# A change to a kernel

A Trainium2 kernel in raw Bass. Each change is traced through the code before it is run; then its result is given, and at the end why.

## The inputs

From the reference program:

~~~python
D_MODEL = 1024
BATCH = 1
SEQ = 256
DEPTH = 1
HEAD_DIM = 64
SB_HEADS = 8
DIL_GROUPS = ((128, 1), (512, 4), (2048, 16))
DIL_HEADS_PER_GROUP = 4
N_DIL_GROUPS = len(DIL_GROUPS)
DIL_HEADS = DIL_HEADS_PER_GROUP * N_DIL_GROUPS
SB_WIDTH = SB_HEADS * HEAD_DIM
DIL_WIDTH = DIL_HEADS * HEAD_DIM
DIL_OUT_WIDTH = DIL_HEADS_PER_GROUP * HEAD_DIM
IN_COLS = 3 * SB_WIDTH + 3 * DIL_WIDTH + 2 * D_MODEL
Q_BLOCK = 128
ROPE_THETA = 10000.0
PEER_HEADS = 8
PEER_NKEYS = 128
PEER_EXPERTS = PEER_NKEYS * PEER_NKEYS
PEER_QDIM = 256
PEER_HALF = PEER_QDIM // 2
PEER_TOPK = 16
PEER_TOKEN_CHUNK = 128
N_MOD = 6
EPS = 1e-6
PLE_DIM = 256
SGU_CHUNK = 128
SGU_GROUPS = 8
SGU_WIDTH = D_MODEL
SGU_GROUP_DIM = SGU_WIDTH // SGU_GROUPS
ATT_HEADS = 16
ATT_WIDTH = ATT_HEADS * HEAD_DIM
MOBA_BLOCK = 256
MOBA_TOPK = 3
Q_CHUNK = 64
REL_BUCKETS = 32
REL_MAX_DIST = 1024
D_FF = 4 * D_MODEL
SPLITS = (SGU_WIDTH, SGU_WIDTH, ATT_WIDTH, ATT_WIDTH, ATT_WIDTH, D_MODEL, D_MODEL)
def setup_inputs(seed=0):
    out = dict(first_inputs(seed))
    for name, value in second_inputs(seed + 1).items():
        if name != "x":
            out[name + "_2"] = value
    return out
def setup_inputs(seed=0):
    import zlib
    import numpy as np
    out = dict(_drawn_inputs(seed))
    spreads = {}
    factors = {'b_ada': 5.446,
     'g_mix': 8.0,
     'g_ffn': 6.124,
     'ln_v_g_2': 4.943,
     'ln_v_b_2': 8.0,
     'norm_ple_g_2': 26.278}
    for name, (base, spread) in spreads.items():
        noise = np.random.default_rng([zlib.crc32(name.encode()), seed]).standard_normal(out[name].shape)
        drawn = base * np.exp(spread * noise) if base else spread * noise
        out[name] = __import__('jax').numpy.asarray(drawn.astype(out[name].dtype))
    for name, factor in factors.items():
        out[name] = (out[name] * factor).astype(out[name].dtype)
    return out
~~~

## The kernel

This version passes the check below. Parts that the changes do not touch are left out, as marked.

~~~python
from contextlib import ExitStack
import numpy as np
import concourse.bass as bass
from concourse import mybir
F32 = mybir.dt.float32
U32 = mybir.dt.uint32
ALU = mybir.AluOpType
ACT = mybir.ActivationFunctionType
AX = mybir.AxisListType
P = 128
T, D = 256, 1024
TT, KC = T // P, D // P
# ... lines 13 to 18 left out
NH, NK, TOPK = 8, 128, 16
NU = TT * NH
DFF = 4096
AH = 16
NBUCK = 32
PLE = 256
EPS = 1e-6
SCALE = HD ** -0.5
# ... lines 27 to 39 stand in the diff
FIRST = list(STICKS)
FIRST += [("sv", j) for j in range(SB_PAIRS)]
# ... lines 42 to 60 left out
for n in range(LEAD + QUARTERS):
    if turn_here > NH * TOPK or n % 16 == 15 and n // 16 < SPREAD:
        TURN_AT.append(None)
    else:
        TURN_AT.append(turn_here)
# ... lines 66 to 75 stand in the diff
def late_gates(phase):
    return [(("lga", "lgb")[n % 2], n // 2) for n in range(4 * (phase + 1), 4 * (phase + 2))]
# ... lines 78 to 95 left out
    TURNS += len(turns_here)
assert TURNS == NH * TOPK + 1
# ... lines 98 to 104 stand in the diff
loads, held = [0] * (PAIRS + len(GUESTS) // 2), [None] * PAIRS
order = list(range(PAIRS))
# ... lines 107 to 113 stand in the diff
        p = SLOT[KEPT[pair[0]]][0] // 2
        order.append(p)
    elif pair[0] in GUESTS:
        p = PAIRS + GUESTS.index(pair[0]) // 2
        loads[p] += 1
    else:
        if pair[0] == ("lga", 0):
            order = [0]
        p = order.pop(0)
        if pair[0] not in KEPT.values():
            order.append(p)
# ... lines 125 to 134 left out
        self.sem, self.n, self.reg, self.per, self.at = sem, 0, None, 0, 0
# ... lines 136 to 141 left out
        self.reg, self.per, self.at = reg, per, self.n
# ... lines 143 to 145 left out
def build(nc, A, K, out):
    with ExitStack() as ctx:
# ... lines 148 to 151 left out
        idents = sb("ident", [P, 4 * HALF])
        ident, swap, twice = idents[:, 0:P], idents[:, HALF:HALF + P], idents[:, P + HALF:P + 2 * HALF]
        ones = sb("ones", [P, P])
# ... lines 155 to 158 left out
        tmp = sb("tmp", [P, KC, T])
# ... lines 160 to 163 left out
        ring = sb("ring", [P, RING, KC, P])
# ... lines 165 to 177 left out
        arena = sb("arena", [P, ARENA])
        carved = [0]
        def carve(*shape, dt=F32):
            n = int(np.prod(shape))
            ap = arena[:, carved[0]:carved[0] + n]
            carved[0] += n
            assert carved[0] <= ARENA, carved[0]
            if dt is not F32:
                ap = ap.bitcast(dt)
            if len(shape) == 2:
                ap = ap.rearrange("p (a b) -> p a b", b=shape[1])
            elif len(shape) == 3:
                ap = ap.rearrange("p (a b c) -> p a b c", b=shape[1], c=shape[2])
            return ap
        at_gate = carved[0]
# ... lines 193 to 195 left out
        at_dil = carved[0]
# ... lines 197 to 199 left out
        mark = carved[0]
        zm, ez, sp = carve(2, 512), carve(2, 512), carve(2, 512)
        carved[0] = mark
# ... lines 203 to 208 left out
        carved[0] = SECOND_END
        raw = tmp[:, 0:4, :].rearrange("p (a s) t -> p a s t", s=2)
        rope_a, rope_b = tmp[:, 4:6, :], tmp[:, 6:8, :]
        swapped = merged[:, 4:8, :].rearrange("p (a s) t -> p a s t", s=2)
        at_rows = carved[0]
# ... lines 214 to 220 stand in the diff
        qT = carve(4, P)
        s16 = carve(2, TOPK)
        i16 = carve(2, TOPK, dt=U32)
        i16f = carve(2, TOPK)
        cand, cand_w = carve(TOPK, TOPK), carve(TOPK * TOPK)
        carved[0] -= TOPK * TOPK
        hot = carve(2 * TOPK, TOPK)
        pos = carve(TOPK, dt=U32)
# ... lines 229 to 240 stand in the diff
        sub = arena[:, at_gate:at_gate + 3 * 2 * NK].rearrange("p (a b n) -> p a b n", a=3, b=2)
        squares = tmp[:, 0:4, :].rearrange("p a t -> p (a t)").rearrange("p (c t) -> p c t", t=P)
# ... lines 243 to 245 left out
        row_slots = [own_rows[:, n, :] for n in range(OWN)]
        row_slots += [b[:, :, :].rearrange("p c t -> p (c t)") for b in (tmp, merged)]
        row_slots += [ring[:, n:n + 2, :, :].rearrange("p s c n -> p (s c n)") for n in range(0, VR, 2)]
        ada_slots = [arena[:, lo:lo + KC * 512].rearrange("p (b k) -> p b k", k=D)
                     for lo in (at_rows, at_rows + KC * 512, at_gate, at_dil)]
        c_tanh = hT[:, 0:4, :].rearrange("p c t -> p (c t)")
        shift_cols = cand.rearrange("p a b -> p (a b)").rearrange("p (h t) -> p h t", t=P)
        at_attention, at_second = at_rows, at_gate + 3 * 2 * NK
# ... lines 254 to 260 stand in the diff
        v_att = carve(TT, D)
        at_ff = carved[0]
        s0, p0 = carve(2, 512), carve(2, 512)
        q2T = carve(KC, P)
        qk_tok = carve(2, 512)
        carved[0] = at_ff
# ... lines 267 to 269 left out
        soft_neg, soft_sum, soft_inv = carve(2, 4), carve(AH), carve(AH)
        assert carved[0] <= at_attention, carved[0]
        carved[0] = at_attention
        rel1 = carve(AH, T)
        s1, p1 = carve(2, 1024), carve(2, 1024)
        y_b = qk_tok.rearrange("p a n -> p (a n)")
        ple = sgu_v, tmp[:, 4:8, :].rearrange("p a t -> p (a t)")
# ... lines 277 to 280 left out
        sguT = tmp[:, 0:4, :].rearrange("p a t -> p (a t)").rearrange("p (c t) -> p c t", t=P)
# ... lines 282 to 289 left out
        ps["S0"], ps["S1"] = wide[:, 0:512], wide[:, 512:1024]
# ... lines 291 to 303 left out
        ada_used, mod_ready, c_in = sem("ada_used"), sem("mod_ready"), sem("c_in")
# ... lines 305 to 316 left out
        dotted, v_used, y_high = sem("dotted"), sem("v_used"), sem("y_high")
        act_arg, act_tanh, wgt_ready, diag_ready = sem("act_arg"), sem("act_tanh"), sem("wgt_ready"), sem("diag_ready")
        w_used = sem("w_used")
        tables_in, mask_in, sgu_ready = sem("tables_in"), sem("mask_in"), sem("sgu_ready")
        diag2_ready, vec_a_in, vec_b_in = sem("diag2_ready"), sem("vec_a_in"), sem("vec_b_in")
# ... lines 322 to 330 left out
        rel1_in = sem("rel1_in")
# ... lines 332 to 345 left out
        def emptied(name):
            bank, n = use[name]
            return free[bank], n + 1
# ... lines 349 to 356 left out
        def down_row(n):
            return row_slots[ROW_SLOT[n][0]][:, D:2 * D]
# ... lines 359 to 367 left out
        def _(pe):
            mm = nc.tensor.matmul
            projections = [0]
            def claim(bank, name):
                n = claims[bank]
                claims[bank] += 1
                use[name] = (bank, n)
                if n > 0:
                    pe.wait_ge(free[bank], n)
                return ps[bank]
# ... lines 378 to 380 left out
            def finish(m, name):
                m.then_inc(done[use[name][0]], 1)
# ... lines 383 to 551 left out
            def tile_norm(bank, name, nth):
                b = claim(bank, name)
                for c in range(KC):
                    pe.wait_ge(sq_ready, KC * nth + c + 1)
                    m = mm(b[:, 0:P], ones[:, :], squares[:, c, :], start=c == 0, stop=c == KC - 1)
                finish(m, name)
            def norm_part(c):
                pe.wait_ge(sq_ready, c + 1)
                m = mm(ps["SA"][:, 0:P], ones[:, :], squares[:, c, :], start=c == 0, stop=c == KC - 1)
                if c == KC - 1:
                    finish(m, ("norm2", 0))
            def turn_rows(t, half, b):
                bank = claim(b, ("rows", t, half))
# ... lines 565 to 568 left out
                finish(m, ("rows", t, half))
            def query(u, half):
                t, h = divmod(u, NH)
                name = (f"q{u}", half)
                bank = claim_m(name) if u < NH + 2 else claim("SA", name)
                w = tile(name)
                for c in range(KC):
                    if u in (1, NH) and half == 0:
                        pe.wait_ge(*row_block_there(t, c))
                    m = mm(bank[:, 0:P], w[:, c, :], hT[:, c, tile_tok(t)], start=c == 0, stop=c == KC - 1)
                finish(m, (f"q{u}", half))
            def scores(u):
                bank = claim("OT", ("sub", u))
                for half in range(2):
                    pe.wait_ge(*emptied((f"q{u}", half)))
                    m = mm(bank[:, half * NK:(half + 1) * NK], qT[:, 2 * (u % 2) + half, :],
                           keysT[:, 2 * head_of(u) + half, :], start=True, stop=True)
                finish(m, ("sub", u))
            def first_query(half, c):
                w = tile(("q0", half))
                pe.wait_ge(gain_ready, c + 1)
                m = mm(ps[f"T{half}"][:, 0:P + 1], w[:, c, :], gained[:, c, :], start=c == 0, stop=c == KC - 1)
                if c == KC - 1:
                    finish(m, ("q0", half))
            def half_scores(half):
                name = ("sub", 0, half)
                bank = claim(("OT", "S1")[half], name)
                pe.wait_ge(*emptied(("q0", half)))
                mm(bank[:, NK:2 * NK], shift_cols[:, half, :], keysT[:, half, :], start=True, stop=True)
                finish(mm(bank[:, 0:NK], qT[:, half, :], keysT[:, half, :], start=True, stop=True), name)
            def accumulate(n):
                t, at = divmod(n, NH * TOPK)
                first, last = at == 0, at == NH * TOPK - 1
                if first:
                    claim("T0", ("y", t, 0))
                    claim("T1", ("y", t, 1))
# ... lines 605 to 611 stand in the diff
                bottom = mm(ps["T1"][high, :], d[high, :], row[high, 0:512], start=first, stop=last)
                if last:
                    finish(top, ("y", t, 0))
                    finish(bottom, ("y", t, 1))
                    pe.wait_ge(*produced(("y", t, 1)))
                    pe.sem_inc(v_used, 1)
                else:
                    bottom.then_inc(v_used, 1)
            def exchange(t):
                bank = claim("SA", ("high", t))
                pe.wait_ge(y_high, 2 * t + 2)
                finish(mm(bank, swap, products[t][:, 512:1024], start=True, stop=True), ("high", t))
            def turn_x(t, half):
                bank = claim(("S0", "S1")[half], ("xrows", t, half))
# ... lines 626 to 629 left out
                finish(m, ("xrows", t, half))
            def spread_gt2(half):
                bank = claim(("S0", "S1")[half], ("gt2", half))
# ... lines 633 to 638 stand in the diff
            pe.wait_ge(squares_ready, 1)
            for c in range(KC // 2):
                m = mm(bank[:, 0:T], ones[:, :], tmp[:, c, :], start=c == 0, stop=c == KC // 2 - 1)
            finish(m, "norm1")
# ... lines 643 to 718 left out
            def beside(phase, k):
# ... lines 720 to 751 left out
                elif at in ((5, 9), (5, 11)):
                    turn_rows(1, (k - 9) // 2, ("SA", "S0")[(k - 9) // 2])
                elif at in ((5, 13), (5, 14)):
                    turn_x(0, k - 13)
                elif at in ((6, 2), (6, 3)):
# ... lines 757 to 762 stand in the diff
                    if k in (5, 7):
                        query(phase + 3, (k - 5) // 2)
# ... lines 765 to 773 left out
            def turn(t, name, sources):
                bank = claim(turned(t, turns[0]), name)
# ... lines 776 to 778 left out
                finish(m, name)
# ... lines 780 to 782 left out
            def quarter(t, n, bank, left, first, last, name):
                w = tile((f"w{t}", n)).rearrange("p c n -> p (c n)").rearrange("p (c n) -> p c n", n=512)
                for c in range(2):
                    m = mm(bank, left[c], w[:, c, :], start=first and c == 0, stop=last and c == 1)
                if last:
                    finish(m, name)
# ... lines 789 to 793 left out
            def last_half(number):
                for name, lo, hi in LAST[1][1:]:
                    bank = claim_m((name, 1))
                    for q in range(4):
                        w = tile(("w1", number + q)).rearrange("p c n -> p (c n)").rearrange("p (c n) -> p c n", n=512)
                        for c in range(2):
                            m = mm(bank[:, 0:hi - lo], h_b[:, 2 * q + c, :], w[:, c, lo - 512:hi - 512],
                                   start=q + c == 0, stop=q + c == 4)
                    finish(m, (name, 1))
            def second_scores(t, a):
# ... lines 804 to 806 left out
                banks = claim("S0", ("s", t, a, 0)), claim("S1", ("s", t, a, 1))
# ... lines 808 to 814 left out
            def second_probs(t, a):
                s = (s0, s1)[t][:, a % 2, :]
# ... lines 817 to 819 left out
            def second_out(t, a):
                p = (p0, p1)[t][:, a % 2, :]
                bank = claim("SA", ("o", t, a))
# ... lines 823 to 828 left out
                for g in range(2):
                    for jj in range(2):
                        i, h = 2 * g + jj, 2 * jj + g
                        at = a * 256 + h * HD
                        for keys in range(t + 1):
                            n = i * (t + 1) + keys
                            for lo in (0, HALF):
                                m = mm(bank[lo:lo + HALF, h * HD:(h + 1) * HD], p[:, n * P + lo:n * P + lo + HALF],
                                       v_att[:, keys, at:at + HD], start=keys == 0, stop=keys == t)
                finish(m, ("o", t, a))
            def mix(t, half):
                bank = claim("SA", ("mix", t, half))
# ... lines 841 to 843 left out
                for n in range(4):
                    g = 4 * half + n
                    m = mm(bank[:, n * P:(n + 1) * P], sguT[:, g, :], sgu_v[:, g * P:(g + 1) * P], start=True, stop=True)
                finish(m, ("mix", t, half))
            def pieces(t, w, q):
# ... lines 849 to 860 left out
                    second_probs(t, w - 6)
                elif at in ((8, 0), (9, 0), (10, 0), (11, 0)):
# ... lines 863 to 868 stand in the diff
                    turn(t, ("mT", t, half), halves(y_b, half))
                elif at in ((16, 2), (17, 0)):
# ... lines 871 to 960 left out
        def _(eng):
            eng.dma_start(vecT[:, :], K["vecT"]).then_inc(vec_in, 16)
            eng.dma_start(xT[:, :, :].rearrange("p c t -> p (c t)"), A["x"]).then_inc(x_in, 16)
            eng.dma_start(silu_row, A["c"].partition_broadcast(P)).then_inc(c_in, 16)
# ... lines 965 to 981 left out
            def first_tiles(lo, hi):
                for name in FIRST[lo:hi:2]:
# ... lines 984 to 986 left out
                    if name in GUESTS:
                        eng.wait_ge(ada_used, 16 + 4 * (7 if slot - RING < 4 else 8))
# ... lines 989 to 993 left out
                    eng.dma_start(to, src).then_inc(tile_in[slot // 2], 16)
            def free_slot(name, slot):
                held = BEFORE[name]
                if name[0] in ("w0", "w1") and slot < VR and held[0] not in ("w0", "w1"):
                    eng.wait_ge(*row_taken(landings[OWN + LENT + slot // 2][-1]))
                elif held is None:
                    return
                elif held[0] in ("w0", "w1") and isinstance(quarter_done[held], int):
                    eng.wait_ge(w_used, quarter_done[held])
                elif held[0] in ("w0", "w1"):
                    eng.wait_ge(*produced(quarter_done[held]))
                else:
                    eng.wait_ge(*produced(last_use(held)))
            def first_blocks(c):
                for s in range(2):
                    eng.dma_start(ada_slots[c // 2][:, 2 * (c % 2) + s, :], w_ada_v[:, KC * s + c, :]).then_inc(first_in[s][c], 16)
# ... lines 1010 to 1017 left out
            for dst, n in ((tri, "tri"), (stick_neg, "stick_neg")):
                eng.dma_start(dst, K[n]).then_inc(const_in, 16)
            for dst, n in ((cosT, "cos"), (sinT, "sin"), (dil_neg, "dil_neg"), (iota, "iota")):
                eng.dma_start(dst, K[n]).then_inc(const2_in, 16)
            eng.dma_start(idents[:, :], K["ident"]).then_inc(ident_in, 16)
            eng.dma_start(keysT[:, :, :].rearrange("p a b -> p (a b)"), A["peer_keys"]).then_inc(key_in, 16)
            first_tiles(12, FIRST.index(("q9", 0)))
            eng.wait_ge(*produced(("out1", KC - 1)))
            eng.wait_ge(*row_block_there(1, KC - 1))
# ... lines 1027 to 1036 stand in the diff
            first_tiles(ALONE + 4, len(FIRST))
            eng.wait_ge(o_ready, 2)
            eng.dma_start(out[0, tile_tok(1), 512:1024], o_tok[:, 512:1024]).then_inc(out_done, 16)
        @block.gpsimd
        def _(pool):
            nc.gpsimd.memset(ones[:, :], 1.0).then_inc(setup_done, 1)
# ... lines 1043 to 1051 left out
            def gather(n):
                u, k = divmod(n, TOPK)
                s, _, held = ROW_SLOT[n]
                if s == OWN and held is None:
# ... lines 1056 to 1059 left out
                elif s < OWN:
                    for name in GUESTS[2 * s:2 * s + 2]:
                        pool.wait_ge(*produced(last_use(name)))
                elif s >= OWN + LENT:
                    for slot in (2 * (s - OWN - LENT), 2 * (s - OWN - LENT) + 1):
                        name = [name for name in FIRST[:SHARED] if SLOT[name][0] == slot][-1]
                        pool.wait_ge(*produced(last_use(name)))
                pool.indirect_dma_start(row_slots[s], None, A["peer_uv"],
# ... lines 1068 to 1076 left out
        def _(act):
            st = Steps(act_step)
            F = nc.scalar.activation
            def copy(name, dst, width=T):
                act.wait_ge(*produced(name))
                F(dst, ps[use[name][0]][:, 0:width], ACT.Copy).then_inc(released(name), 1)
            def own():
                act.wait_ge(st.sem, st.now())
            def stick_soft0(g):
# ... lines 1086 to 1088 left out
                F(ez[:, g, :], ez[:, g, :], ACT.Exp, scale=-1.0).then_inc(st.tick(), 1)
                own()
                F(ez[:, g, :], ez[:, g, :], ACT.Ln, bias=ones[:, 0:1]).then_inc(stick_ln, 1)
# ... lines 1092 to 1098 left out
            def stick_old(g):
                act.wait_ge(*produced(("score1k0", g)))
                F(zm[:, 0, :], ps["S0"], ACT.Copy, scale=SCALE).then_inc(free["S0"], 1)
            def stick_soft1(g):
# ... lines 1103 to 1106 left out
                F(ez, ez, ACT.Exp, scale=-1.0).then_inc(st.tick(), 1)
                own()
                F(ez, ez, ACT.Ln, bias=ones[:, 0:1]).then_inc(stick_ln, 1)
# ... lines 1110 to 1117 left out
            def dil_scale(t, i, h):
                n = (384, 768)[t]
                act.wait_ge(dil_inv, 4 * t + 2 * i + h + 1)
                F(sd[:, h, 0:n], sd[:, h, 0:n], ACT.Copy, scale=dil_rcp[:, h:h + 1]).then_inc(dil_p, 1)
            def dil_take(t, i):
                act.wait_ge(*produced((f"dilo{t}", i)))
                F(odl[:, i, tile_tok(t)], ps["OT"][:, 0:P], ACT.Copy).then_inc(free["OT"], 1)
            def turned0(i, h):
                copy(("turn0", i, h), pt[:, h, 0:384], 384)
            def turned1(i, h):
                for part in range(2):
                    copy(("turn1", i, h, part), pt[:, h, 384 * part:384 * (part + 1)], 384)
            def tile_squares(t, c):
                F(squares[:, c, :], xT[:, c, tile_tok(t)], ACT.Square).then_inc(sq_ready, 1)
            def tile_root(name, t):
                act.wait_ge(*produced(name))
                F(rt[:, tile_tok(t)], ps[use[name][0]][:, 0:P], ACT.Sqrt, bias=eps, scale=1.0 / D)\
                    .then_inc(released(name), 1)
            def tile_shift(t):
                for c in range(KC if t == 1 else KC // 2):
                    if c % 4 == 0:
                        act.wait_ge(scaled, KC + 2 * t + c // 4 + 1)
                    F(hT[:, c, tile_tok(t)], squares[:, c, :], ACT.Identity, bias=mod[3][:, c:c + 1],
                      scale=gain2[:, c:c + 1] if t == 1 else 1.0).then_inc(h_norm2, 1)
            def query_take(u, half):
                copy((f"q{u}", half), qT[:, 2 * (u % 2) + half, :], P)
            def score_take(u):
                act.wait_ge(*produced(("sub", u)))
                F(sub[:, u % 3].rearrange("p a n -> p (a n)"), ps["OT"][:, 0:2 * NK], ACT.Copy).then_inc(free["OT"], 1)
# ... lines 1147 to 1151 left out
            def gelu_tanh(n):
                s, ks = n // TOPK % 2, slice(n % TOPK - 1, n % TOPK + 1)
                act.wait_ge(act_arg, n // 2 + 1)
                F(act_t[:, s, ks], act_b[:, s, ks], ACT.Tanh, scale=GELU_C).then_inc(act_tanh, 1)
# ... lines 1156 to 1168 stand in the diff
            act.wait_ge(vec_in, 16)
            act.wait_ge(setup_done, 3)
            F(warm[:, 1:2], eps, ACT.Tanh)
            act.wait_ge(x_in, 16)
            for c in range(0, KC // 2, 2):
                F(tmp[:, c:c + 2, :], xT[:, c:c + 2, :], ACT.Square).then_inc(squared, 1)
            act.wait_ge(c_in, 16)
            F(c_tanh, silu_row, ACT.Tanh, scale=0.5).then_inc(silu_half, 1)
            F(warm[:, 0:1], eps, ACT.Sqrt)
            act.wait_ge(*produced("norm1"))
            F(rt[:, :], ps["SA"][:, 0:T], ACT.Sqrt, bias=eps, scale=1.0 / D).then_inc(free["SA"], 1)
            for c in range(KC):
                act.wait_ge(scaled, c + 1)
                F(hT[:, c, :], tmp[:, c, :], ACT.Identity, bias=mod[0][:, c:c + 1], scale=mod[1][:, c:c + 1])\
                    .then_inc(h_norm1, 1)
            def stick_copy(i):
                copy(STICKS[i], (qs, ks)[i // 2 % 2][:, i // 4 * 2:i // 4 * 2 + 2, :].rearrange("p j t -> p (j t)"), 2 * T)
            def dil_raw(x):
                if x > 1:
                    act.wait_ge(roped_ready, x - 1)
                copy(("dq", x), raw[:, x % 2, 0, :])
                copy(("dk", x), raw[:, x % 2, 1, :])
# ... lines 1191 to 1199 left out
            copy(("sv", 0), vs[:, 0, :], SBW)
# ... lines 1201 to 1211 left out
            copy(("dvA", 0), vd[:, 0, 0:512], 512)
            turned0(0, 0)
            copy(("dvB", 0), vd[:, 0, 512:768])
# ... lines 1215 to 1237 left out
            def shift_scores(half):
                name = ("sub", 0, half)
                act.wait_ge(*produced(name))
                F(sub[:, 0, half, :], ps[use[name][0]][:, NK:2 * NK], ACT.Copy).then_inc(shift_scored, 1)
            act.wait_ge(*produced(("q0", 0)))
            F(qT[:, 0, :], ps["T0"][:, 0:P], ACT.Copy).then_inc(st.tick(), 1)
            shift_spread(0)
            act.wait_ge(*produced(("q0", 1)))
            F(qT[:, 1, :], ps["T1"][:, 0:P], ACT.Copy).then_inc(st.tick(), 1)
            act.wait_ge(first_sum, 1)
            F(first_root[:, 1:2], first_root[:, 0:1], ACT.Sqrt, bias=eps, scale=1.0 / D).then_inc(first_sqrt, 1)
# ... lines 1249 to 1262 left out
            def beside(phase, k):
# ... lines 1264 to 1314 left out
                elif at in ((5, 10), (5, 12)):
                    half = (k - 10) // 2
                    copy(("rows", 1, half), h_rows[1][:, half * 512:(half + 1) * 512], 512)
                elif at in ((5, 14), (5, 15)):
                    copy(("xrows", 0, k - 14), x_tok[:, 0, (k - 14) * 512:(k - 13) * 512], 512)
                elif at in ((6, 3), (6, 4)):
                    copy(("xrows", 1, k - 3), x_tok[:, 1, (k - 3) * 512:(k - 2) * 512], 512)
                elif at == (6, 6):
                    for c in range(KC):
                        m = F(gt2_diag[:, c, :], ident[:, :], ACT.Copy, scale=mod[5][:, c:c + 1])
# ... lines 1325 to 1330 stand in the diff
                if phase + 3 < NU:
                    if k in (6, 8):
# ... lines 1333 to 1349 left out
            def root(src, dst, signal, bias):
                F(col2[:, dst:dst + 1], col2[:, src:src + 1], ACT.Sqrt, bias=bias, scale=1.0 / D).then_inc(signal, 1)
            def gelu_take(name, t, n):
# ... lines 1353 to 1357 left out
                F(z2, ps[use[(name, t)][0]], ACT.Copy, scale=col2[:, R4:R4 + 1]).then_inc(released((name, t)), 1)
                act.wait_ge(*emptied((name, t)))
                F(sq2, z2, ACT.Square).then_inc(gelu_sq, 1)
            def gelu_tanh2(t, n):
                act.wait_ge(gelu_arg, 4 * t + n + 1)
                F(sq2, sq2, ACT.Tanh, scale=GELU_C).then_inc(gelu_th, 1)
            def scaled_copy(name, t, dst):
                act.wait_ge(*produced((name, t)))
                F(dst, ps[use[(name, t)][0]], ACT.Copy, scale=col2[:, R4:R4 + 1]).then_inc(released((name, t)), 1)
            def turned(name, dst):
                act.wait_ge(*produced(name))
                F(dst, ps[use[name][0]].rearrange("p (c t) -> p c t", t=P), ACT.Copy).then_inc(released(name), 1)
            def second_exp(t, a):
                W = (t + 1) * P
                s = (s0, s1)[t][:, a % 2, :]
# ... lines 1373 to 1383 left out
            def gate_tanh(name, t, n):
# ... lines 1385 to 1389 left out
                F((z2, sq2)[n % 2], ps[use[(name, t)][0]], ACT.Tanh, scale=col2[:, R4H:R4H + 1])\
# ... lines 1391 to 1395 left out
            def taken(t, w, q):
# ... lines 1397 to 1407 left out
                        act.wait_ge(out_done, 2 * 16)
                    square_sum(t, sgu_v, sgu_u, LN_SQ, None).then_inc(st.tick(), 1)
# ... lines 1410 to 1415 stand in the diff
                    turned(("qT", t, 0), q2T[:, 0:4, :])
                elif at == (5, 0):
                    scaled_copy("bq1", t, qk_tok[:, 0, :])
# ... lines 1419 to 1427 stand in the diff
                elif at == (6, 1):
                    turned(("qT", t, 1), q2T[:, 4:8, :])
# ... lines 1430 to 1453 left out
                elif at == (14, 1) and t == 0:
                    for tt in range(TT):
                        copy(("plp0", tt), half_of(ple[tt], 0), 512)
                elif at == (15, 0):
                    if t == 0:
                        for tt in range(TT):
                            copy(("plp1", tt), half_of(ple[tt], 1), 512)
# ... lines 1461 to 1497 left out
            def middle_sum(t):
                act.wait_ge(x_sum, t + 1)
                square_sum(t, x_tok[:, t, :], v_att[:, 1, :], X3_SQ).then_inc(st.tick(), 1)
                own()
# ... lines 1502 to 1508 stand in the diff
            def ple_tanh(t, part):
# ... lines 1510 to 1512 left out
                F(last_tanh(lo, hi), ps[use[(name, t)][0]][:, 0:hi - lo], ACT.Tanh, scale=col2[:, R6H:R6H + 1])\
# ... lines 1514 to 1520 left out
            def second_block(t, step):
# ... lines 1522 to 1545 left out
                F(col2[:, X7_ROOT:X7_ROOT + 1], col2[:, X7_SQ + len(LAST[t]) - 1:X7_SQ + len(LAST[t])], ACT.Sqrt,
                  bias=col2[:, X7_SUM:X7_SUM + 1], scale=1.0 / D).then_inc(root_7, 1)
                act.wait_ge(o_gained, t + 1)
                act.wait_ge(r7_ready, t + 1)
                F(half_of(o_tok, 0), half_of(o_tok, 0), ACT.Copy, scale=col2[:, R7:R7 + 1]).then_inc(st.tick(), 1)
                own()
                act.dma_start(out[0, tile_tok(t), 0:512], half_of(o_tok, 0)).then_inc(out_done, 16)
                if t == 0:
                    act.wait_ge(o_ready, 1)
                    act.dma_start(out[0, tile_tok(t), 512:1024], half_of(o_tok, 1)).then_inc(out_done, 16)
                    act.dma_start(vec_b, A["ln_v_g_2"].partition_broadcast(P)).then_inc(vec_b_in, 16)
# ... lines 1557 to 1568 left out
        def _(dve):
# ... lines 1570 to 1610 left out
                V.scalar_tensor_tensor(heads(zm[:, 1, :]), heads(ps["S1"]), SCALE, masked(4), ALU.mult, ALU.add)\
# ... lines 1612 to 1617 left out
            def stick_less1(g):
# ... lines 1619 to 1621 left out
                V.tensor_tensor(zm[:, 1, :], zm[:, 1, :], ps["S1"], ALU.subtract).then_inc(released(("sums1k1", g)), 1)
# ... lines 1623 to 1727 left out
            def route_first():
# ... lines 1729 to 1732 left out
                V.tensor_copy(expert[:, 0, 0:1], expert_f[:, 0:1]).then_inc(idx_ready, 1)
# ... lines 1734 to 1736 left out
            def route_index(u, lo=0, hi=TOPK):
# ... lines 1738 to 1744 left out
                V.tensor_copy(pos_f[:, :, ks], pos_ab[:, :, ks]).then_inc(st.tick(), 1)
# ... lines 1746 to 1770 left out
                V.tensor_copy(expert[:, u % 3, ks], expert_f[:, ks]).then_inc(idx_ready, 1)
            def dot(n):
# ... lines 1773 to 1777 left out
                V.scalar_tensor_tensor(up_row(n), up_row(n), 1.0, h_rows[u // NH], ALU.mult, ALU.mult,
                                       accum_out=act_x[:, u % 2, k:k + 1]).then_inc(dotted, 1)
# ... lines 1780 to 1786 left out
            def activate(n):
# ... lines 1788 to 1790 left out
                V.scalar_tensor_tensor(act_a[:, s, ks], x, GELU_A, x, ALU.mult, ALU.mult).then_inc(st.tick(), 1)
                own()
                V.scalar_tensor_tensor(act_b[:, s, ks], act_a[:, s, ks], 1.0, x, ALU.add, ALU.mult).then_inc(act_arg, 1)
# ... lines 1794 to 1804 left out
            V.tensor_tensor(tmp[:, 4:8, :], xT[:, 4:8, :], xT[:, 4:8, :], ALU.mult).then_inc(st.tick(), 1)
            dve.wait_ge(squared, 2)
            own()
            V.tensor_tensor(tmp[:, 0:4, :], tmp[:, 0:4, :], tmp[:, 4:8, :], ALU.add).then_inc(squares_ready, 1)
# ... lines 1809 to 1815 left out
            for c in range(KC):
                V.tensor_tensor(tmp[:, c, :], xT[:, c, :], rstd[:, :], ALU.mult).then_inc(st.tick(), 1)
# ... lines 1818 to 1945 left out
            def low_product(t):
# ... lines 1947 to 1954 left out
                for b, r in ((0, slice(0, HALF)), (1, slice(HALF, P))):
# ... lines 1956 to 1969 left out
                V.tensor_tensor(x_high, x_high, high, ALU.add).then_inc(x_sum, 1)
            def normed(t):
# ... lines 1972 to 1978 stand in the diff
                V.tensor_tensor(dst, ps[use[name][0]].rearrange("p (c t) -> p c t", t=P),
                                gains.unsqueeze(2).broadcast_to([P, 4, P]), ALU.mult).then_inc(released(name), 1)
# ... lines 1981 to 2005 left out
            def ln_scale(t, part):
                if part == 0:
# ... lines 2008 to 2030 stand in the diff
                V.tensor_reduce(soft_neg[:, a % 2, :], s[:, 0:4 * W].rearrange("p (j k) -> p j k", k=W), AX.X, ALU.max,
# ... lines 2032 to 2170 left out
            def second_block(t, step):
# ... lines 2172 to 2186 left out
                    fourth_factor(0)
                for w, (name, count) in enumerate(GROUPS):
# ... lines 2189 to 2195 stand in the diff
                    ple_add(t, part)
                    if part == len(LAST[t]) - 1:
# ... lines 2198 to 2208 left out
                V.scalar_tensor_tensor(half_of(o_tok, 1), half_of(x_tok[:, t, :], 1), c2(R7), half_of(vec_b, 1),
# ... lines 2210 to 2221 left out
def shape_constants():
    f = np.float32
    p, t = np.arange(P), np.arange(T)
    half = HD // 2
    inv = (f(10000.0) ** (-np.arange(half, dtype=f) / f(half))).astype(f)
    ang = (t.astype(f)[:, None] * inv[None, :]).astype(f)
    K = {"ident": np.eye(P, dtype=f)[:, np.r_[0:P, 0:HALF, 0:HALF]], "tri": (p[:, None] >= p[None, :]).astype(f),
         "cos": np.cos(ang).astype(f).T[p % half], "sin": np.sin(ang).astype(f).T[p % half]}
    K["ident"][:, P + HALF:] += np.eye(P, dtype=f)[:, HALF:]
    K["sin"] *= np.where(p % HD < half, -1, 1).astype(f)[:, None]
    before = np.where(p[:, None] < p[None, :], 0, NEG)
# ... lines 2233 to 2253 left out
def in_pairs(tiles, order=None):
# ... lines 2255 to 2259 left out
def lay_out(inputs):
# ... lines 2261 to 2272 left out
    table = np.concatenate([x.pop("rel_bias_2"), np.full((1, AH), NEG, np.float32)], 0)
# ... lines 2274 to 2286 left out
    order = [2, 3, 4, 6, 5, 7, 8, 9, 0, 1, 10, 11, 12, 13]
# ... lines 2288 to 2293 left out
def kernel(**inputs):
# ... lines 2295 to 2297 left out
    arrays, A, K = {}, {}, {}
    laid, vec = lay_out(inputs)
    for name, value in laid.items():
        arrays[f"in_{name}"] = np.ascontiguousarray(value)
        A[name] = nc.dram_tensor(f"in_{name}", arrays[f"in_{name}"].shape, F32, kind="ExternalInput").ap()
    constants = shape_constants()
    constants["vecT"] = vec
    for name, value in constants.items():
        arrays[f"const_{name}"] = np.ascontiguousarray(value)
        K[name] = nc.dram_tensor(f"const_{name}", value.shape, F32, kind="ExternalInput").ap()
# ... lines 2308 to 2311 left out
~~~

## The check

Each version is built for the chip and then run in the instruction-level simulator with its race detector on. The run must end, and the outputs must be finite and agree with the reference within bounds. A version can fail by a data race, a semaphore race, a deadlock, NaN or inf, wrong values, a read of memory that it has not written, or a refusal by the build. The simulator fills memory that was never written with NaN and refuses most reads of bytes that still belong to an earlier tile.

## Change 1, to the kernel above

~~~diff
--- before.py
+++ after.py
@@ -27,13 +27,14 @@
 GELU_A, GELU_C = 0.044715, float(np.sqrt(2.0 / np.pi))
 NEG = -1e30
 LOWEST = -3.0e38
-RING = 12
-OWN, LENT, VR = 3, 2, 6
+RING = 14
+OWN, LENT, VR = 3, 2, 8
 ROW_SLOTS = OWN + LENT + VR // 2
-EARLY = 63
+EARLY = 62
 LAG = 2
-ARENA = 28272
-SECOND_END = 18254
+ARENA = 27248
+SECOND_END = 17792
+DIAGONALS = 8
 BANKS = ("M0", "M1", "SA", "S0", "S1", "T0", "T1", "OT")
 VECTORS = ("g_mix", "g_ffn", "g_final", "norm_mix_g_2", "norm_ffn_g_2", "norm_ple_g_2", "norm_final_g_2")
 STICKS = [(s, j) for lo in (0, 2) for s in ("sq", "sk") for j in (lo, lo + 1)]
@@ -66,10 +67,10 @@
         turn_here += 1
 def due(n):
     return [n - LAG] if LAG <= n < NU * TOPK else list(range(n - LAG, n)) if n == NU * TOPK else []
-OPENERS, CYCLES = (4, 6, 0, 1, 3, 2, 7), ((4, 6, 0, 1, 3, 2, 7, 5), (0, 1, 6, 7, 5, 2))
+OPENERS, CYCLES = (4, 6, 0, 1, 3, 2, 7, 8), ((4, 6, 0, 1, 3, 2, 7, 8, 5), (6, 0, 1, 2, 7, 8, 5))
 ROW_SLOT, landings = [], {s: [] for s in range(ROW_SLOTS)}
 for n in range(NU * TOPK):
-    s = (OPENERS + 7 * CYCLES[0])[n] if n < EARLY else CYCLES[1][(n - EARLY) % len(CYCLES[1])]
+    s = (OPENERS + 6 * CYCLES[0])[n] if n < EARLY else CYCLES[1][(n - EARLY) % 7]
     ROW_SLOT.append((s, len(landings[s]) + 1, landings[s][-1] if landings[s] else None))
     landings[s].append(n)
 HALF = P // 2
@@ -98,7 +99,7 @@
 ALONE = len(FIRST)
 PLP = range(sum(n for _, n in GROUPS[:WINDOW["plp"]]), sum(n for _, n in GROUPS[:WINDOW["plp"] + 1]))
 FIRST += [("w1", n) for n in range(QUARTERS) if n not in PLP]
-LATE = ALONE - 8
+LATE = ALONE - 12
 PAIRS = RING // 2
 KEPT = {("q8", half): ("q7", half) for half in (0, 1)}
 SLOT, BEFORE = {}, {}
@@ -107,7 +108,7 @@
 for n in range(0, len(FIRST), 2):
     pair = FIRST[n:n + 2]
     if n == SHARED:
-        order = [4, 5, 3]
+        order = [6, 4, 5]
     elif n == LATE:
         order = sorted(range(VR // 2), key=lambda s: landings[OWN + LENT + s][-1]) + order
     if pair[0] in KEPT:
@@ -214,7 +215,7 @@
         own_rows = carve(OWN, 2 * D)
         gained = arena[:, carved[0]:carved[0] + KC * (P + 1)].rearrange("p (c t) -> p c t", t=P + 1)
         h_rows0 = carve(D)
-        dg = carve(16, HALF)
+        dg = carve(DIAGONALS, HALF)
         mark = carved[0]
         silu_row = carve(D)
         carved[0] = mark
@@ -229,12 +230,13 @@
         pos_ab = carve(2, TOPK, dt=U32)
         pos_f = carve(2, TOPK)
         pick = carve(2, TOPK)
-        expert_f = carve(TOPK)
+        expert_f = pos_f[:, 0, :]
         expert = carve(3, TOPK, dt=U32)
         best = carve(2, TOPK)
         gate_w, gate_n = carve(2, TOPK), carve(2, 1)
         gate_s, gate_r = carve(2, 1), carve(2, 1)
-        act_x, act_a, act_b, act_t = carve(2, TOPK), carve(2, TOPK), carve(2, TOPK), carve(2, TOPK)
+        act_x, act_a, act_b = carve(2, TOPK), carve(2, TOPK), carve(2, TOPK)
+        act_t = act_b
         act_g = carve(2, TOPK)
         wgt = carve(2, TOPK)
         dil_neg_max, dil_sum, dil_rcp = carve(2), carve(2), carve(2)
@@ -254,7 +256,7 @@
         carved[0] = at_second
         x_tok = carve(TT, D)
         gt2_row = carve(D)
-        rel0 = carve(AH, P)
+        rel0 = tmp[:, 4:8, :].rearrange("p a (h k) -> p (a h) k", k=P), carve(AH // 2, P)
         vec_a, vec_b = carve(D), carve(D)
         h_a, h_b = carve(KC, P), carve(KC, P)
         sgu_v, sgu_u = carve(D), carve(D)
@@ -605,7 +607,7 @@
                 pe.wait_ge(diag_ready, n + 1)
                 pe.wait_ge(*landed_rows(n))
                 low, high = slice(0, HALF), slice(HALF, P)
-                d, row = dg[:, n % 16, :], down_row(n)
+                d, row = dg[:, n % DIAGONALS, :], down_row(n)
                 mm(ps["T0"][low, :], d[low, :], row[low, 0:512], start=first, stop=last)
                 mm(ps["T1"][low, :], d[high, :], row[high, 512:1024], start=first, stop=last)
                 top = mm(ps["T0"][high, :], d[low, :], row[low, 512:1024], start=first, stop=last)
@@ -633,6 +635,12 @@
                 pe.wait_ge(diag2_ready, 1)
                 m = mm(bank, ones[:, :], gt2_diag[:, 4 * half:4 * half + 4, :], start=True, stop=True)
                 finish(m, ("gt2", half))
+            def spread_row(which, nth, half):
+                row, there = ((vec_a, vec_a_in), (vec_b, vec_b_in))[which]
+                name = (("va_row", "vb_row")[which], nth, half)
+                bank = claim(("S0", "S1")[half], name)
+                pe.wait_ge(there, 16 * nth + 16)
+                finish(mm(bank, ones[0:1, :], row[0:1, half * 512:(half + 1) * 512], start=True, stop=True), name)
             pe.wait_ge(setup_done, 3)
             pe.wait_ge(vec_in, 16)
             bank = claim("SA", "norm1")
@@ -757,6 +765,9 @@
                     turn_x(1, k - 2)
                 elif at in ((6, 8), (6, 9)):
                     spread_gt2(k - 8)
+                elif at in ((6, 11), (6, 13)):
+                    for half in range(2):
+                        spread_row((k - 11) // 2, 0, half)
                 if phase < 3 and k in (1, 4, 9, 12):
                     tile_gate(1, late_gates(phase)[(1, 4, 9, 12).index(k)])
                 if phase + 3 < NU:
@@ -863,6 +874,12 @@
                     second_out(t, w - 8)
                 elif at in ((10, 3), (11, 3)):
                     mix(t, w - 10)
+                elif at == (1, 1) and t == 0:
+                    for half in range(2):
+                        spread_row(0, 1, half)
+                elif at in ((17, 2), (19, 3)) and t == 0:
+                    for half in range(2):
+                        spread_row((w - 17) // 2, (2, 1)[(w - 17) // 2], half)
                 elif at in ((13, 2), (15, 0)):
                     half = w // 15
                     pe.wait_ge(merged2, 2 * t + half + 1)
@@ -1027,10 +1044,12 @@
             eng.dma_start(sgu_mask, K["sgu_mask"]).then_inc(mask_in, 16)
             eng.dma_start(sguT.rearrange("p a b -> p (a b)"), A["w_sgu_spatial_2"]).then_inc(mask_in, 16)
             eng.dma_start(pT[:, :, :].rearrange("p a b -> p (a b)"), A["p_2"]).then_inc(tables_in, 16)
-            eng.dma_start(rel0.rearrange("p a b -> p (a b)"), A["rel0"]).then_inc(tables_in, 16)
+            for half in range(2):
+                eng.dma_start(rel0[half].rearrange("p a b -> p (a b)"), A["rel0"][:, half * 8 * P:(half + 1) * 8 * P])\
+                    .then_inc(tables_in, 16)
             eng.dma_start(bsT, A["b_sgu_spatial_2"]).then_inc(tables_in, 16)
-            eng.dma_start(vec_a, A["g_final"].partition_broadcast(P)).then_inc(vec_a_in, 16)
-            eng.dma_start(vec_b, A["ln_v_g_2"].partition_broadcast(P)).then_inc(vec_b_in, 16)
+            eng.dma_start(vec_a[0:1, :], A["g_final"].partition_broadcast(1)).then_inc(vec_a_in, 16)
+            eng.dma_start(vec_b[0:1, :], A["ln_v_g_2"].partition_broadcast(1)).then_inc(vec_b_in, 16)
             first_tiles(FIRST.index(("q9", 0)), ALONE + 4)
             eng.wait_ge(v_used, NU * TOPK)
             eng.dma_start(rel1.rearrange("p a b -> p (a b)"), A["rel1"]).then_inc(rel1_in, 16)
@@ -1156,13 +1175,16 @@
             def diagonal(n):
                 u, k = divmod(n, TOPK)
                 act.wait_ge(wgt_ready, n // 2 + 1)
-                if n >= 16:
-                    act.wait_ge(v_used, n - 15)
-                F(dg[:, n % 16, :], twice, ACT.Copy, scale=wgt[:, u % 2, k:k + 1]).then_inc(diag_ready, 1)
+                if n >= DIAGONALS:
+                    act.wait_ge(v_used, n - DIAGONALS + 1)
+                F(dg[:, n % DIAGONALS, :], twice, ACT.Copy, scale=wgt[:, u % 2, k:k + 1]).then_inc(diag_ready, 1)
             def high_halves(t):
                 for b, r in ((0, slice(HALF, P)), (1, slice(0, HALF))):
                     act.wait_ge(*produced(("y", t, b)))
                     F(products[t][r, 512:1024], ps[f"T{b}"][r, :], ACT.Copy).then_inc(y_high, 1)
+            def row_take(which, nth):
+                for half in range(2):
+                    copy((("va_row", "vb_row")[which], nth, half), (vec_a, vec_b)[which][:, half * 512:(half + 1) * 512], 512)
             def gate_tile(t, s, c, name):
                 act.wait_ge(*produced(name))
                 F(gate[:, t * KC + c, s, :], ps[use[name][0]][:, 0:P], ACT.Tanh, scale=0.5).then_inc(released(name), 1)
@@ -1325,6 +1347,8 @@
                     m.then_inc(diag2_ready, 1)
                 elif at in ((6, 9), (6, 10)):
                     copy(("gt2", k - 9), gt2_row[:, (k - 9) * 512:(k - 8) * 512], 512)
+                elif at in ((6, 12), (6, 14)):
+                    row_take((k - 12) // 2, 0)
                 if phase < 3 and k in (2, 5, 10, 13):
                     name = late_gates(phase)[(2, 5, 10, 13).index(k)]
                     gate_tile(1, ("lga", "lgb").index(name[0]), name[1], name)
@@ -1410,6 +1434,10 @@
                 elif at == (3, 2):
                     own()
                     root(LN_SQ, LN_ROOT, ln_root, eps4)
+                elif at == (1, 3) and t == 0:
+                    row_take(0, 1)
+                elif at in ((18, 1), (20, 1)) and t == 0:
+                    row_take((w - 18) // 2, (2, 1)[(w - 18) // 2])
                 elif at == (4, 0):
                     scaled_copy("bk0", t, qk_tok[:, 1, :])
                 elif at == (4, 1):
@@ -1419,9 +1447,11 @@
                 elif at == (5, 1):
                     turned(("kT", t, 0), k2T[:, 0:4, tile_tok(t)])
                     act.wait_ge(v_normed, t + 1)
-                    act.dma_start(vec_b, A["norm_final_g_2"].partition_broadcast(P)).then_inc(vec_b_in, 16)
                     if t == 0:
-                        act.dma_start(vec_a, A["g_final"].partition_broadcast(P)).then_inc(vec_a_in, 16)
+                        act.dma_start(vec_b[0:1, :], A["norm_final_g_2"].partition_broadcast(1)).then_inc(vec_b_in, 16)
+                        act.dma_start(vec_a[0:1, :], A["g_final"].partition_broadcast(1)).then_inc(vec_a_in, 16)
+                    else:
+                        act.dma_start(vec_b, A["norm_final_g_2"].partition_broadcast(P)).then_inc(vec_b_in, 16)
                 elif at == (6, 0):
                     scaled_copy("bk1", t, qk_tok[:, 1, :])
                     second_exp(t, 0)
@@ -1502,7 +1532,10 @@
                 root(X3_SQ, X3_ROOT, root_3, eps)
             def fourth_sum(t):
                 act.wait_ge(x_mid, t + 1)
-                act.dma_start(vec_a, A["ln_v_b_2"].partition_broadcast(P)).then_inc(vec_a_in, 16)
+                if t == 0:
+                    act.dma_start(vec_a[0:1, :], A["ln_v_b_2"].partition_broadcast(1)).then_inc(vec_a_in, 16)
+                else:
+                    act.dma_start(vec_a, A["ln_v_b_2"].partition_broadcast(P)).then_inc(vec_a_in, 16)
                 square_sum(t, x_tok[:, t, :], v_att[:, 1, :], X4_SQ).then_inc(st.tick(), 1)
                 own()
                 root(X4_SQ, X4_ROOT, root_4, eps)
@@ -1972,7 +2005,8 @@
                 dve.wait_ge(root_3, t + 1)
                 V.reciprocal(c2(R3), c2(X3_ROOT)).then_inc(st.tick(), 1)
                 own()
-                dve.wait_ge(vec_a_in, 32 * t + 16)
+                for half in range(2):
+                    dve.wait_ge(*emptied(("va_row", 2 * t, half)))
                 V.scalar_tensor_tensor(x_tok[:, t, :], x_tok[:, t, :], c2(R3), vec_a, ALU.mult, ALU.mult).then_inc(x_mid, 1)
             def turned(name, dst, gains):
                 dve.wait_ge(*produced(name))
@@ -2008,23 +2042,32 @@
                     dve.wait_ge(ln_root, t + 1)
                     V.reciprocal(c2(LN_INV), c2(LN_ROOT)).then_inc(st.tick(), 1)
                     own()
-                    dve.wait_ge(vec_b_in, 32 * t + 16)
+                    if t == 0:
+                        for half in range(2):
+                            dve.wait_ge(*emptied(("vb_row", 0, half)))
+                    else:
+                        dve.wait_ge(vec_b_in, 48)
                     V.scalar_tensor_tensor(sgu_v, sgu_v, c2(LN_INV), vec_b, ALU.mult, ALU.mult).then_inc(st.tick(), 1)
                 else:
                     own()
-                    dve.wait_ge(vec_a_in, 32 * t + 32)
+                    if t == 0:
+                        for half in range(2):
+                            dve.wait_ge(*emptied(("va_row", 1, half)))
+                    else:
+                        dve.wait_ge(vec_a_in, 64)
                     V.tensor_tensor(sgu_v, sgu_v, vec_a, ALU.add).then_inc(v_normed, 1)
             def second_soft(t, a):
                 W = (t + 1) * P
-                s, table = (s0, s1)[t][:, a % 2, :], (rel0, rel1)[t]
+                s, table = (s0, s1)[t][:, a % 2, :], rel0[a // 2] if t == 0 else rel1
+                len_heads = AH // 2 if t == 0 else AH
                 if a == 0:
-                    dve.wait_ge(*((tables_in, 48) if t == 0 else (rel1_in, 16)))
+                    dve.wait_ge(*((tables_in, 64) if t == 0 else (rel1_in, 16)))
                 for g in range(2):
                     name = ("s", t, a, g)
                     dve.wait_ge(*produced(name))
                     V.scalar_tensor_tensor(s[:, 2 * g * W:2 * (g + 1) * W].rearrange("p (j k) -> p j k", k=W),
                                            ps[use[name][0]][:, 0:2 * W].rearrange("p (j k) -> p j k", k=W), SCALE,
-                                           table[:, 4 * a + g:4 * a + g + 3:2, :], ALU.mult, ALU.add)\
+                                           table[:, 4 * a % len_heads + g:4 * a % len_heads + g + 3:2, :], ALU.mult, ALU.add)\
                         .then_inc(released(name), 1)
                 for g in range(2):
                     dve.wait_ge(*emptied(("s", t, a, g)))
@@ -2189,7 +2232,11 @@
                     for q in range(count):
                         added(t, w, q)
                         step()
-                dve.wait_ge(vec_b_in, 32 * t + 32)
+                if t == 0:
+                    for half in range(2):
+                        dve.wait_ge(*emptied(("vb_row", 1, half)))
+                else:
+                    dve.wait_ge(vec_b_in, 64)
                 dve.wait_ge(x_ple, 2 * t + 1)
                 V.tensor_tensor(half_of(o_tok, 0), half_of(x_tok[:, t, :], 0), half_of(vec_b, 0), ALU.mult).then_inc(o_gained, 1)
                 for part in range(1, len(LAST[t])):
~~~

### Trace

1. The diff in order.
 - Constants: `RING` 12→14, `VR` 6→8, `EARLY` 63→62, `ARENA` 28272→27248, `SECOND_END` 18254→17792, new `DIAGONALS = 8`.
 - `OPENERS`, `CYCLES`, `ROW_SLOT`: row slots 0..8 in place of 0..7.
 - `LATE`, `order`: tile pairs over the larger ring.
 - `dg`: 16 slots of 64 become 8. It sits between `h_rows0` and `silu_row`.
 - `expert_f` aliases `pos_f[:, 0, :]`; `act_t` aliases `act_b`.
 - `rel0`: one half in `tmp[:, 4:8, :]`, one half carved.
 - PE: `dg` index, `spread_row` on S0 and S1, its calls.
 - Sync: `rel0` as two DMAs; `vec_a`, `vec_b` loaded to partition 0.
 - ACT: `diagonal` waits, `row_take`, one-row reloads for t=0.
 - DVE: waits in the third norm, `ln_scale`, `second_soft` and `second_block`.

2. Row slots. `ROW_SLOTS` = 3 + 2 + 8//2 = 9. The early list has 8 + 6·9 = 62 entries, which equals `EARLY`. Each cycle names 0..8 once. The late cycle has seven entries and the modulus is 7. Slot 3 (`tmp`) is taken at n=4, 12, 21, ..., 57 and never after; slot 4 (`merged`) last at n=53. The indices hold.

3. Diagonals. `diagonal(n)` writes `dg[:, n % 8, :]` after `v_used >= n - 7`. For n=8 that is 1, the end of accumulate(0), whose slot 0 is reused. For n=255 it is 248, the end of accumulate(247), slot 7. `due` lags by 2, under 8. Neither a race nor a cycle appears here.

4. Aliases. `act_t = act_b` makes `gelu_tanh` run in place on the same `s, ks`, behind `act_arg`; a later `activate` on that slot parity comes two units on. `expert_f` overwrites `pos_f[:, 0, :]`; whether every `pos_f` read precedes it lies in lines 1746 to 1770, which are left out. Nothing printed shows a fault.

5. Arena addresses, because `dg` shrank. `carved[0] = SECOND_END` = 17792, the four following views do not carve, and `at_rows = carved[0]` is 17792.
 - `own_rows = carve(OWN, 2 * D)`: 6144 floats, 17792..23936.
 - `gained` is a view and does not advance the counter.
 - `h_rows0 = carve(D)`: 23936..24960.
 - `dg = carve(DIAGONALS, HALF)`: 8·64 = 512, 24960..25472.
 - `mark = carved[0]`, then `silu_row = carve(D)`: 25472..26496.

 Before the change `dg` took 1024, so `silu_row` began at `at_rows` + 6144 + 1024 + 1024 = `at_rows` + 8192.

6. Does anything depend on that 8192? `ada_slots` is built from raw offsets that the diff does not alter: `for lo in (at_rows, at_rows + KC * 512, at_gate, at_dil)`, each `KC * 512` = 4096 floats. Slot 0 is 17792..21888. Slot 1 is 21888..25984. Formerly slot 1 ended at `at_rows` + 8192, exactly where `silu_row` began. Now it ends at 25984 while `silu_row` begins at 25472, so 512 floats, 2048 bytes per partition, are shared.

7. Is the shared range written? `first_blocks(c)` does `eng.dma_start(ada_slots[c // 2][:, 2 * (c % 2) + s, :], w_ada_v[:, KC * s + c, :])`. With k=1024, slot 1 holds blocks at 21888, 22912, 23936 and 24960. For c=0, s=0 the target is slot 0 block 0, clear of `silu_row`. For c=2, s=0 it is 21888..22912, clear. For c=3, s=1 it is block 3, 24960..25984, whose upper half covers the first 512 floats of `silu_row`. The last, c=7, s=1, falls in slot 3 at `at_dil`, elsewhere. The function covers c up to 7 with semaphores `first_in[s][c]`; the calling lines are left out, but four slots of two c each serve c=0..7.

8. Is there an order that makes the sharing harmless? `silu_row` is filled by the third DMA of the sync queue, `A["c"].partition_broadcast(P)` with `c_in`, and read by ACT after `act.wait_ge(c_in, 16)`: `F(c_tanh, silu_row, ACT.Tanh, scale=0.5)`. `first_blocks` contains no wait on `c_in` or `silu_half`. The Trainium skill's DMA page says that two DMAs through the same engine or queue are not ordered in their writes, and that only the full completion semaphore orders them. So the weight block's write is unordered with the `c` write and with ACT's read. A wait in the left-out callers could remove that pair; it would not save the values if the modulation dots still read `silu_row`, and those reads are also left out. The printed lines order nothing.

9. Remaining places, `rel0`. `tmp[:, 4:8, :]` gives 4·2 = 8 heads of 128. A DMA count of three before `rel0`'s last half, plus `bsT`, makes `tables_in` 64: `pT`, two halves, `bsT`. `second_soft` waits 64. Heads for a=0..3: 4a % 8 = 0, 4, 0, 4 in table halves 0, 0, 1, 1, correct. `ple[1]` takes the same bytes only at (14, 1).

10. Vector rows. `vec_a_in` counts: `g_final` 16, `ln_v_b_2` 32, `g_final` 48, `ln_v_b_2` 64. `spread_row` waits 16, 32, 48 for nth 0, 1, 2; DVE waits 64 for the direct load at t=1. `vec_b_in`: 16, 32 spread, 48 and 64 direct. The operand `ones[0:1, :]` against a one-partition row broadcasts to 128 partitions. Each reload follows `x_mid` or `v_normed`, after its reader. These agree.

11. Second stage: `rel0` gives back 1024 floats while `SECOND_END` falls by 462, so `carved[0] <= at_attention` keeps room. The SBUF total cannot be formed from the printed lines.

12. Weighing: the one fault found is the 512-float overlap of `ada_slots[1]` and `silu_row`, met in the opening loads. Unordered DMA writes and an ACT read on those bytes point to a data race; overwritten conditioning values, hence wrong outputs, would be the second reading.

Verdict before the run: it fails with a data race (chance of passing: 6 in 100).

### Result

The version failed with a data race.

~~~text
RaceCondition: Single-core race (core 0)
WRITE(arena) without proper synchronization with prior op WRITE(arena) that updates c_in to 16, but this WRITE only waited on c_in >= 0. Both are SDMA packets (numbered per (queue, engine) ring, over the whole run, in the order their producers registered them): prior is packets on HWDGE queue of SP (qSPDynamicHW) engines 0,1,2,3,4,5,6,7,8,9,10,11,12,13,14,15 (#2 on engine 0); current is packets on HWDGE queue of SP (qSPDynamicHW) engines 0,1,2,3,4,5,6,7,8,9,10,11,12,13,14,15 (#14 on engine 0): same ring (engine 0), but no packet from #2 up to (not including) #14 carries DMB or WB, and a bit on [cut]
Prior Instruction I-4922 :  SP DMACopy out=[dt.float32@arena_set+25472:[[27248, 128], [1, 1024]]] in=[dt.float32@in_c_set:[[0, 128], [1, 1024]]] queue=qSPDynamicHW mode=Copy oob_is_err=True cce_op=AluOpType.bypass single_packet=False ant_dge_precooked=True  update:S[c_in]+=16
Current Instruction I-4934 :  SP DMACopy out=[dt.float32@arena_set+24960:[[27248, 128], [1, 1024]]] in=[dt.float32@in_w_ada_set+1441792:[[1024, 128], [1, 1024]]] queue=qSPDynamicHW mode=Copy oob_is_err=True cce_op=AluOpType.bypass single_packet=False ant_dge_precooked=True  update:S[first_in1_3]+=16
~~~

## Trying a fix

Steps 5 to 8 found this fault. Prior I-4922 fills `silu_row` at 25472; current I-4934, updating `first_in1_3`, fills block 3 of `ada_slots[1]` at 24960, 1024 floats on, sharing 512. The engine 0 note is cut. The temporary row must start at 25984.

~~~diff
--- before.py
+++ after.py
@@ -218,4 +218,5 @@
         dg = carve(DIAGONALS, HALF)
         mark = carved[0]
+        carved[0] = at_rows + 2 * KC * 512
         silu_row = carve(D)
         carved[0] = mark
~~~

`silu_row` becomes 25984..27008, clear of both row-side weight slots and below `ARENA` 27248. Resetting to `mark` leaves the later layout unchanged. It now lies over `hot`, `pos`, `pick` and `expert` too, which likely are first written in routing after the modulation. The remaining risk is an early write there, or a fault in unprinted slot loads or at `at_dil` that the first race hid; passing is more likely. Chance of passing: 77 in 100.

The patched version passed the check.

The pass confirms that separating `silu_row` from slot 1 removes the reported race and that no second fault stopped this run; the patched version was not run on a chip. The patch cures the fault, adds no wait and gives up nothing of the change. The forecast's early-write risk rested on left-out lines. Its "must start at 25984" is too strict: 25984 is the lowest start above slot 1, and any start from there to 26214 keeps the 1024 floats inside `ARENA` and below `dil_neg_max`.

## Why change 1 failed

The Trainium skill's DMA page gives the rule: DMAs on one queue are not ordered in their writes; a wait for the first one's full completion semaphore, made before the second is issued, orders them.

In the kernel before the change, `dg` of 1024 floats put `silu_row` at 18254 + 8192 = 26446, exactly the end of slot 1. On a chip, differing data landing on the same bytes in no fixed order could damage a weight block or the row that `F(c_tanh, silu_row, ...)` reads.

The trace in hindsight. Steps 5 to 8 decided it.

Step 2's "Each cycle names 0..8 once" holds for the early cycle only: the late one, `(6, 0, 1, 2, 7, 8, 5)`, leaves out 3 and 4, as the same step's "never after" needs.

Step 9 is false twice. "three before `rel0`'s last half": two precede it, `pT` and the first half, and `bsT` follows; the total 64 holds. "only at (14, 1)": `plp1` also writes `ple[1]` at (15, 0).

Step 10, "Each reload follows `x_mid` or `v_normed`", is false: the `ln_v_g_2` reload of `vec_b` follows `act.wait_ge(o_ready, 1)`.

Steps 4, 7, 8 and 11 met left-out lines. The first result settles step 8's doubt about callers: the weight load had no counted wait on `c_in`. The patched version's pass answers step 4's aliasing doubt for the simulator only. No second fault showed.

To carry over. When a carved buffer changes size, recompute every view built from raw offsets over the same arena, and compare its range with that of each buffer whose place has moved and that is in use at the same time. Two DMA loads that then overlap must be kept apart, or the second must come behind the first one's completion, even on one queue (for instance by a wait for its full semaphore, or for a reader that had waited for it), and behind the last read of the first one's data.
